# Mixer output projection moved onto the seven-product `Down` scheme, with `Down` given its block range, plain row blocks and bank order as parameters

A Trainium2 kernel in Tile, reviewed for correctness before it was run.

## The reference

~~~python
import jax, jax.numpy as jnp
from jax import lax
import numpy as np
D_MODEL = 1024
BATCH = 1
SEQ = 512
DEPTH = 2
CHUNK = 64
Q_BLOCK = 128
N_BRANCHES = 3
BRANCH_WIDTH = 512
SB_HEADS = 8
SB_HEAD_DIM = BRANCH_WIDTH // SB_HEADS
CONV_CHANNELS = BRANCH_WIDTH
CONV_WIDTH = 31
GLA_HEADS = 4
GLA_KEY_DIM = BRANCH_WIDTH // 2
GLA_VALUE_DIM = BRANCH_WIDTH
GLA_HEAD_K = GLA_KEY_DIM // GLA_HEADS
GLA_HEAD_V = GLA_VALUE_DIM // GLA_HEADS
GLA_GATE_RANK = 16
GLA_GATE_TAU = 16.0
D_FF = 2816
NORM_EPS = 1e-6
IN_WIDTHS = (
    BRANCH_WIDTH, BRANCH_WIDTH, BRANCH_WIDTH,
    2 * CONV_CHANNELS,
    GLA_KEY_DIM, GLA_KEY_DIM, GLA_VALUE_DIM,
    GLA_VALUE_DIM,
    GLA_GATE_RANK,
    N_BRANCHES * D_MODEL,
)
IN_WIDTH = sum(IN_WIDTHS)
kernel_name = "hybrid_stickbreak_conformer_gla_trunk"
def rms_norm(x, g):
    xf = x.astype(jnp.float32)
    y = xf * lax.rsqrt(jnp.mean(xf * xf, axis=-1, keepdims=True) + NORM_EPS)
    return (y * g.astype(jnp.float32)).astype(x.dtype)
def swiglu_ffn(h, w_gate, w_up, w_down):
    return (jax.nn.silu(h @ w_gate) * (h @ w_up)) @ w_down
def stick_breaking_attention(q, k, v):
    b, nh, s, dh = q.shape
    nb = s // Q_BLOCK
    q_blocks = q.reshape(b, nh, nb, Q_BLOCK, dh).transpose(2, 0, 1, 3, 4)
    key_pos = jnp.arange(s)
    scale = dh ** -0.5
    def one_block(args):
        q_blk, blk = args
        z = jnp.einsum('bhqd,bhkd->bhqk', q_blk, k).astype(jnp.float32) * scale
        query_pos = blk * Q_BLOCK + jnp.arange(Q_BLOCK)
        earlier = key_pos[None, :] < query_pos[:, None]
        log_keep = jnp.where(earlier, jax.nn.log_sigmoid(-z), 0.0)
        log_stick = lax.cumsum(log_keep, axis=3, reverse=True) - log_keep
        w = jnp.where(earlier, jnp.exp(jax.nn.log_sigmoid(z) + log_stick), 0.0)
        return jnp.einsum('bhqk,bhkd->bhqd', w.astype(v.dtype), v)
    out = lax.map(one_block, (q_blocks, jnp.arange(nb)))
    return out.transpose(1, 2, 0, 3, 4).reshape(b, nh, s, dh)
def conformer_conv(u_glu, conv_w, conv_b, ln_g, ln_b):
    a, g = jnp.split(u_glu, 2, axis=-1)
    u = a * jax.nn.sigmoid(g)
    y = lax.conv_general_dilated(
        u, conv_w[:, None, :], window_strides=(1,),
        padding=[(CONV_WIDTH - 1, 0)],
        dimension_numbers=('NWC', 'WIO', 'NWC'),
        feature_group_count=CONV_CHANNELS) + conv_b
    yf = y.astype(jnp.float32)
    mu = jnp.mean(yf, axis=-1, keepdims=True)
    var = jnp.mean(jnp.square(yf - mu), axis=-1, keepdims=True)
    yn = (yf - mu) * lax.rsqrt(var + NORM_EPS) * ln_g.astype(jnp.float32) + ln_b.astype(jnp.float32)
    return jax.nn.silu(yn).astype(u.dtype)
def gla_chunked(q, k, v, log_alpha):
    b, s, nh, dk = q.shape
    dv = v.shape[-1]
    n = s // CHUNK
    def to_chunks(t):
        return t.reshape(b, n, CHUNK, nh, t.shape[-1]).transpose(1, 0, 2, 3, 4)
    la_c = to_chunks(log_alpha.astype(jnp.float32))
    decay_to_end = lax.cumsum(la_c, axis=2, reverse=True) - la_c
    chunk_decay = jnp.exp(jnp.sum(la_c, axis=2))
    k_dec = to_chunks(k).astype(jnp.float32) * jnp.exp(decay_to_end)
    q_c = to_chunks(q).astype(jnp.float32) * (dk ** -0.5)
    v_c = to_chunks(v).astype(jnp.float32)
    def step(state, xs):
        q_n, k_n, v_n, lam = xs
        state = lam[..., None] * state + jnp.einsum('bchk,bchv->bhkv', k_n, v_n)
        return state, jnp.einsum('bchk,bhkv->bchv', q_n, state)
    state0 = jnp.zeros((b, nh, dk, dv), jnp.float32)
    _, o = lax.scan(step, state0, (q_c, k_dec, v_c, chunk_decay))
    return o.transpose(1, 0, 2, 3, 4).reshape(b, s, nh, dv).astype(v.dtype)
def hybrid_mixer(h, w_in, conv_w, conv_b, conv_ln_g, conv_ln_b,
                 gla_w_alpha, gla_b_alpha, gla_norm_g, w_branch, w_out):
    b, s, _ = h.shape
    proj = h @ w_in
    offsets = [int(o) for o in np.cumsum(IN_WIDTHS)[:-1]]
    (sb_q, sb_k, sb_v, conv_in, gla_q, gla_k, gla_v, gla_r, gla_lr,
     gate_logits) = jnp.split(proj, offsets, axis=-1)
    def heads(t, nh):
        return t.reshape(b, s, nh, -1)
    sb_out = stick_breaking_attention(
        heads(sb_q, SB_HEADS).transpose(0, 2, 1, 3),
        heads(sb_k, SB_HEADS).transpose(0, 2, 1, 3),
        heads(sb_v, SB_HEADS).transpose(0, 2, 1, 3))
    sb_out = sb_out.transpose(0, 2, 1, 3).reshape(b, s, BRANCH_WIDTH)
    conv_out = conformer_conv(conv_in, conv_w, conv_b, conv_ln_g, conv_ln_b)
    log_alpha = jax.nn.log_sigmoid((gla_lr @ gla_w_alpha + gla_b_alpha).astype(jnp.float32)) / GLA_GATE_TAU
    gla_o = gla_chunked(heads(gla_q, GLA_HEADS), heads(gla_k, GLA_HEADS),
                        heads(gla_v, GLA_HEADS), heads(log_alpha, GLA_HEADS))
    gla_o = rms_norm(gla_o, gla_norm_g.reshape(GLA_HEADS, GLA_HEAD_V))
    gla_out = gla_o.reshape(b, s, GLA_VALUE_DIM) * jax.nn.silu(gla_r)
    branches = jnp.stack([sb_out, conv_out, gla_out], axis=2)
    branch_d = jnp.einsum('bsgw,gwd->bsgd', branches, w_branch)
    gates = jax.nn.sigmoid(gate_logits.reshape(b, s, N_BRANCHES, D_MODEL))
    merged = jnp.sum(gates * branch_d, axis=2)
    return merged @ w_out
def setup_inputs(seed: int = 0) -> dict:
    key = jax.random.key(seed)
    ks = jax.random.split(key, 20)
    def nrm(k, shape, scale):
        return jax.random.normal(k, shape, jnp.float32) * scale
    L, D = DEPTH, D_MODEL
    return {
        "x": nrm(ks[0], (BATCH, SEQ, D), 1.0),
        "norm_pre": 1.0 + nrm(ks[1], (L, 3, D), 0.05),
        "norm_post": 1.0 + nrm(ks[2], (L, 3, D), 0.05),
        "ffn1_w_gate": nrm(ks[3], (L, D, D_FF), D ** -0.5),
        "ffn1_w_up": nrm(ks[4], (L, D, D_FF), D ** -0.5),
        "ffn1_w_down": nrm(ks[5], (L, D_FF, D), D_FF ** -0.5),
        "ffn2_w_gate": nrm(ks[6], (L, D, D_FF), D ** -0.5),
        "ffn2_w_up": nrm(ks[7], (L, D, D_FF), D ** -0.5),
        "ffn2_w_down": nrm(ks[8], (L, D_FF, D), D_FF ** -0.5),
        "w_in": nrm(ks[9], (L, D, IN_WIDTH), D ** -0.5),
        "conv_w": nrm(ks[10], (L, CONV_WIDTH, CONV_CHANNELS), CONV_WIDTH ** -0.5),
        "conv_b": nrm(ks[11], (L, CONV_CHANNELS), 0.02),
        "conv_ln_g": 1.0 + nrm(ks[12], (L, CONV_CHANNELS), 0.05),
        "conv_ln_b": nrm(ks[13], (L, CONV_CHANNELS), 0.02),
        "gla_w_alpha": nrm(ks[14], (L, GLA_GATE_RANK, GLA_KEY_DIM), GLA_GATE_RANK ** -0.5),
        "gla_b_alpha": nrm(ks[15], (L, GLA_KEY_DIM), 0.02),
        "gla_norm_g": 1.0 + nrm(ks[16], (L, GLA_VALUE_DIM), 0.05),
        "w_branch": nrm(ks[17], (L, N_BRANCHES, BRANCH_WIDTH, D), BRANCH_WIDTH ** -0.5),
        "w_out": nrm(ks[18], (L, D, D), D ** -0.5),
    }
def reference(x, norm_pre, norm_post, ffn1_w_gate, ffn1_w_up, ffn1_w_down,
              ffn2_w_gate, ffn2_w_up, ffn2_w_down, w_in, conv_w, conv_b,
              conv_ln_g, conv_ln_b, gla_w_alpha, gla_b_alpha, gla_norm_g,
              w_branch, w_out):
    for l in range(DEPTH):
        h = rms_norm(x, norm_pre[l, 0])
        x = x + 0.5 * rms_norm(swiglu_ffn(h, ffn1_w_gate[l], ffn1_w_up[l], ffn1_w_down[l]), norm_post[l, 0])
        h = rms_norm(x, norm_pre[l, 1])
        m = hybrid_mixer(h, w_in[l], conv_w[l], conv_b[l], conv_ln_g[l], conv_ln_b[l],
                         gla_w_alpha[l], gla_b_alpha[l], gla_norm_g[l], w_branch[l], w_out[l])
        x = x + rms_norm(m, norm_post[l, 1])
        h = rms_norm(x, norm_pre[l, 2])
        x = x + 0.5 * rms_norm(swiglu_ffn(h, ffn2_w_gate[l], ffn2_w_up[l], ffn2_w_down[l]), norm_post[l, 2])
    return x
_drawn_inputs = setup_inputs
def setup_inputs(seed=0):
    import zlib
    import numpy as np
    out = dict(_drawn_inputs(seed))
    spreads = {}
    factors = {'conv_ln_b': 4.672, 'gla_b_alpha': 8.0}
    for name, (base, spread) in spreads.items():
        noise = np.random.default_rng([zlib.crc32(name.encode()), seed]).standard_normal(out[name].shape)
        drawn = base * np.exp(spread * noise) if base else spread * noise
        out[name] = __import__('jax').numpy.asarray(drawn.astype(out[name].dtype))
    for name, factor in factors.items():
        out[name] = (out[name] * factor).astype(out[name].dtype)
    return out
~~~

## The kernel before

This version passed the check below.

Parts that the change does not touch are left out, as marked.

~~~python
from contextlib import ExitStack
import concourse.bass as bass
import concourse.tile as tile
from concourse import mybir
from concourse.masks import make_identity
from concourse._compat import with_exitstack
F32 = mybir.dt.float32
F32R = mybir.dt.float32r
AF = mybir.ActivationFunctionType
ALU = mybir.AluOpType
P = 128
D = 1024
S = 512
NT = S // P
KC = D // P
DFF = 2816
NF = DFF // P
HALF = 512
EPS = 1e-6
HEADS = 8
DH = 64
TAPS = 31
TAIL = 4
SLOTS = {"t": 16, "b": 4, "q": 10, "s": 14}
BANKS = {"pa": 2, "pb": 6}
GH = 4
GDK = 64
GDV = 128
CHUNK = 64
NCH = S // CHUNK
RANK = 16
C_Q, C_K, C_V = 0, 512, 1024
C_A, C_G = 1536, 2048
C_GQ, C_GK, C_GV, C_GR, C_LR, C_GATE = 2560, 2816, 3072, 3584, 4096, 4112
# ... lines 35 to 44 left out
):
    nc = tc.nc
    L = norm_pre.shape[0]
    PSUM = bass.MemoryType.PSUM
    const = ctx.enter_context(tc.tile_pool(name="const", bufs=1))
    resid = ctx.enter_context(tc.tile_pool(name="resid", bufs=1))
    wp = ctx.enter_context(tc.tile_pool(name="wp", bufs=5))
    tp = ctx.enter_context(tc.tile_pool(name="tp", bufs=1))
    gp = ctx.enter_context(tc.tile_pool(name="gp", bufs=2))
    mp = ctx.enter_context(tc.tile_pool(name="mp", bufs=1))
    sm = ctx.enter_context(tc.tile_pool(name="sm", bufs=4))
    psp = ctx.enter_context(tc.tile_pool(name="psp", bufs=1, space=PSUM))
# ... lines 57 to 61 left out
    def slot(name, dt=F32, tag="t"):
        return tp.tile([P, 512], dt, tag=tag, name=name, bufs=SLOTS[tag])
    def bank(n, tag="pb"):
        return psp.tile([P, 512], F32, tag=tag, name=n, bufs=BANKS[tag])
    ident = const.tile([P, P], F32, name="ident")
    make_identity(nc, ident)
    mhalf = const.tile([P, 8], F32, name="mhalf")
    nc.vector.memset(mhalf, -0.5)
    junk = const.tile([P, 512], mybir.dt.bfloat16, name="junk")
    strict = const.tile([P, P], F32, name="strict")
# ... lines 72 to 78 left out
    indic = const.tile([P, 2], F32, name="indic")
# ... lines 80 to 83 left out
    def room(n, dt=F32R):
        cur[n] = resid.tile([P, KC, S], dt, tag=n, name=n)
        return cur[n]
    x_sb = [resid.tile([P, D], F32, name=f"x{i}") for i in range(NT)]
    def load_x(i):
        nc.sync.dma_start(x_sb[i], x_in[0, i * P:(i + 1) * P, :])
    held = [False]
    def split(hi, lo, src):
        pin = pinned if held[0] else lambda x: x
        pin(nc.scalar.copy(hi, src))
        pin(nc.vector.tensor_tensor(lo, src, hi.bitcast(F32), op=ALU.subtract))
    spare = []
    def load_raw(parts):
        if not spare:
            r = wp.tile([P, 5, 512], F32, tag="raw", name="raw", bufs=3)
# ... lines 99 to 103 left out
    def load_w(parts, n):
        raw = load_raw(parts)
        hi = wp.tile([P, 1024], F32R, tag="whi", name="whi")
        lo = wp.tile([P, 1024], F32R, tag="wlo", name="wlo")
        split(hi[:, :n], lo[:, :n], raw[:, :n])
        return hi, lo
    def load_cols(w2d, c0, width=P):
        kc = w2d.shape[0] // P
        n = kc * width
# ... lines 113 to 115 left out
        return v(hi), v(lo)
    def mm_cols(ps, wh, wl, ks=range(KC)):
        for k in ks:
            mm(ps, wh[:, k, :], cur["xh"][:, k, :], start=(k == 0), stop=False)
            mm(ps, wh[:, k, :], cur["xl"][:, k, :], start=False, stop=False)
            mm(ps, wl[:, k, :], cur["xh"][:, k, :], start=False, stop=(k == KC - 1))
    def proj_cols(w2d, c0, name, tag="pb"):
        wh, wl = load_cols(w2d, c0)
        ps = bank(name, tag)
        mm_cols(ps, wh, wl)
        return ps
    def proj_halves(w2d, c0, name, tag):
        wh, wl = load_cols(w2d, c0)
        ps = bank(name, tag)
# ... lines 130 to 133 left out
        yield ps
    def load_kcols(w2d, c0, width):
        out_ = []
        for _ in load_kcols_steps(out_, w2d, c0, width):
            pass
        return out_
    def load_kcols_steps(out_, w2d, c0, width):
        nk = 1024 // width
        v = lambda r: r.rearrange("p (k c) -> p k c", c=width)
        for k0 in range(0, KC, nk):
            hi, lo = load_w([(v, w2d[k0 * P:(k0 + nk) * P, c0:c0 + width].rearrange("(k p) c -> p k c", p=P))], 1024)
            out_ += [(v(hi)[:, k], v(lo)[:, k]) for k in range(nk)]
            yield
    def mm_tok(o, i, w, first=True, half=None):
        t = slice(i * P, (i + 1) * P)
        for k in range(KC):
# ... lines 150 to 155 left out
    def load_g(row):
        g = gp.tile([P, D], F32, tag="g", name="g")
# ... lines 158 to 162 left out
    def rms(srcs):
        ss = sm.tile([P, 2], F32, tag="ss", name="ss")
        for h in range(2):
            nc.scalar.activation(junk, srcs[h], AF.Square, scale=1.0 / 32.0, accum_out=ss[:, h:h + 1])
        ms = sm.tile([P, 1], F32, tag="ms", name="ms")
        nc.vector.tensor_scalar(ms, ss[:, 0:1], ss[:, 1:2], EPS, op0=ALU.add, op1=ALU.add)
        rs = sm.tile([P, 1], F32, tag="rs", name="rs")
        nc.gpsimd.tensor_tensor(rs, ms, mhalf[:, 0:1], op=ALU.pow)
        return rs
    HS = [slice(h * HALF, (h + 1) * HALF) for h in range(2)]
    def pre_norm(i, gB, pooled=(), forms=None):
# ... lines 174 to 178 left out
        for j in range(2):
            if j in pooled:
                nc.scalar.mul(hns[j], hns[j], rs)
            else:
                nc.vector.scalar_tensor_tensor(hns[j], x_sb[i][:, HS[j]], rs, gB[:, HS[j]], op0=ALU.mult, op1=ALU.mult)
        return lambda: arrival(i, hns, forms)
    def arrival(i, hns, forms):
        t = slice(i * P, (i + 1) * P)
        if i == 0:
            room("xh")
            room("xl")
        pts = []
        for j, hn in enumerate(hns):
            pt = bank("pt")
            for k in range(4):
                transpose(pt[:, k * P:(k + 1) * P], hn[:, k * P:(k + 1) * P], ident)
            src = pt.rearrange("p (k t) -> p k t", t=P)
            split(cur["xh"][:, 4 * j:4 * j + 4, t], cur["xl"][:, 4 * j:4 * j + 4, t], src)
            pts.append(src)
        if forms is not None:
            forms.arrive(i, pts)
    class Hand:
        def __init__(self, i, banks, sums, gpost, gpre, factor):
            self.i, self.banks, self.sums, self.gpost, self.gpre, self.factor = i, banks, sums, gpost, gpre, factor
            self.src, self.tn, self.hns = list(banks), [None, None], []
        def x(self, h):
            return x_sb[self.i][:, HS[h]]
        def sum(self, h):
            if self.sums is not None:
                self.src[h] = self.sums(self.i, h, self.banks[h])
        def square(self, h, second=False):
            if h == 0:
                self.ss = sm.tile([P, 2], F32, tag="ss", name="ss")
            pinned(nc.scalar.activation(junk, self.x(h) if second else self.src[h], AF.Square, scale=1.0 / 32.0,
                                        accum_out=self.ss[:, h:h + 1]))
        def mean(self):
            ms = sm.tile([P, 1], F32, tag="ms", name="ms")
            pinned(nc.vector.tensor_scalar(ms, self.ss[:, 0:1], self.ss[:, 1:2], EPS, op0=ALU.add, op1=ALU.add))
            self.rs = sm.tile([P, 1], F32, tag="rs", name="rs")
            nc.gpsimd.tensor_tensor(self.rs, ms, mhalf[:, 0:1], op=ALU.pow)
        def scaled(self, h):
            self.tn[h] = slot("tn", tag="s")
            pinned(nc.vector.scalar_tensor_tensor(self.tn[h], self.src[h], self.factor, self.gpost[:, HS[h]],
                                                  op0=ALU.mult, op1=ALU.mult))
        def half(self, h):
            self.sum(h)
            self.square(h)
            self.scaled(h)
        def add(self):
            for h in range(2):
                pinned(nc.vector.scalar_tensor_tensor(self.x(h), self.tn[h], self.rs, self.x(h),
                                                      op0=ALU.mult, op1=ALU.add))
            for h in range(2 if self.gpre is not None else 0):
                self.square(h, True)
        def normal(self):
            self.hns += [slot("hn", tag="b") for h in range(2)]
            for h, hn in enumerate(self.hns):
                pinned(nc.vector.scalar_tensor_tensor(hn, self.x(h), self.rs, self.gpre[:, HS[h]],
                                                      op0=ALU.mult, op1=ALU.mult))
    def load_rows(w2d, k):
        return load_w([(lambda r: r, w2d[k * P:(k + 1) * P, :])], 1024)
    def mm_out(o, t, sh, sl, wh, wl, st=False, en=False):
        mm(o, sh[:, t], wh, start=st, stop=False, skip_group_check=True)
        mm(o, sh[:, t], wl, start=False, stop=False, skip_group_check=True)
        mm(o, sl[:, t], wh, start=False, stop=en, skip_group_check=True)
    def out_proj(w2d, nk, stat, tail, finish, upcoming, early, head=None):
        ld = lambda k: load_rows(w2d, k)
        fresh = head is None
        if fresh:
            banks = [[bank(f"o{i}{h}", "pb" if i < 3 else "pa") for h in range(2)] for i in range(NT)]
        else:
            banks, rest = head
        def mms(i, h, k, sh, sl, wh, wl):
            mm_out(banks[i][h], slice(i * P, (i + 1) * P), sh, sl, wh[:, HS[h]], wl[:, HS[h]],
                   fresh and k == 0, k == nk - 1)
        for k in range(nk - tail if fresh else 0):
            wh, wl = ld(k)
            sh, sl = stat(k)
            for i in range(NT):
                for h in range(2):
                    mms(i, h, k, sh, sl, wh, wl)
        if fresh:
            rest = [(k, ld(k), stat(k)) for k in range(nk - tail, nk)]
        def token(i):
            for h in range(2):
                for k, (wh, wl), (sh, sl) in rest:
                    mms(i, h, k, sh, sl, wh, wl)
        if early is None:
            for i in range(NT):
                token(i)
                finish(i, banks[i])
            return None
        held[0] = True
        a, b, c, d = [finish(i, banks[i]) for i in range(NT)]
        forms = finish(None, None)
        w, steps = early()
        next(steps)
        token(0)
# ... lines 277 to 282 left out
        a.mean()
        b.sum(1)
        a.normal()
        b.square(1)
# ... lines 287 to 294 left out
        arrival(0, a.hns, forms)
        for k, (wh, wl), (sh, sl) in rest:
            for h in range(2):
                mms(NT - 1, h, k, sh, sl, wh, wl)
        next(steps)
        b.normal()
        for _ in steps:
            pass
        c.add()
        d.sum(0)
        d.sum(1)
        held[0] = False
        def second():
            held[0] = True
            arrival(1, b.hns, forms)
            held[0] = False
# ... lines 311 to 319 left out
            d.normal()
        upcoming.extend((None, second, lambda: arrival(2, c.hns, forms), lambda: arrival(3, d.hns, forms)))
        return w
    class Forms:
        def __init__(self):
            self.first = []
            self.raw = None
            self.parts = {}
        def arrive(self, i, pts):
# ... lines 329 to 339 left out
            for c in range(2):
# ... lines 341 to 344 left out
                for j, n in enumerate(("T3", "T4")):
                    nc.vector.tensor_tensor(self.raw[n][c][:, :, tok], t2, first[j][:, k], op=ALU.add)
        def finish(self, n):
            tag = "b" if n == "T4" else "s"
            hi = [slot(n + "h", F32R, tag).rearrange("p (k t) -> p k t", k=2) for c in range(2)]
# ... lines 350 to 361 left out
    PRODUCTS = (("B11", 0), ("T3", 2), ("T2", 0), ("B21", 1), ("T1", 0), ("T4", 2), ("B22", 0))
    PLACES = (0, 1, 0, 2, 4, 3, 2)
    AHEAD = 6
    def block_tiles(w0, w1, fs, forms, hid, between):
# ... lines 366 to 373 left out
        def load(u):
            r = wp.tile([P, 5, 512], F32, tag="raw", name="raw", bufs=3)
# ... lines 376 to 391 left out
        def prepare(g):
# ... lines 393 to 401 left out
            if g % 2 == 0:
                ring[g // 2] = [wp.tile([P, 1024], F32R, tag=t, name=t).rearrange("p (f c) -> p f c", f=2)
                                for t in ("whi", "wlo")]
            copy(ring[g // 2][0][:, g % 2], r[:, PLACES[j]])
            if g % 2 and j:
                low(g - 1, g)
            elif g % 2 or j == 6:
                low(g, g)
        def product(g):
            u, j = divmod(g, 7)
            name, b = PRODUCTS[j]
            if j == 0:
                banks[u] = [bank(x) for x in "ABC"]
                cps[u] = gp.tile([P, D], F32, tag="g", name="cp")
            ps = banks[u][b][:, H0]
            hi, lo = (t[:, g % 2].rearrange("p (k c) -> p k c", c=P) for t in ring[g // 2])
            first = j in (0, 1, 3)
            for k, (fh, fl) in enumerate(forms.form(name)):
                for m, (a, b_) in enumerate(((hi, fh), (hi, fl), (lo, fh))):
                    mm(ps, a[:, k], b_, start=(first and k == 0 and m == 0), stop=False, skip_group_check=True)
        def parts(u):
            cp = cps[u]
            return [cp[:, x * 256:(x + 1) * 256] for x in range(4)], hid[fs[u]], banks[u]
        def taken(g):
            u, j = divmod(g, 7)
# ... lines 427 to 444 left out
                sub(u2, C[:, H0], u2)
                sub(u4, p7, u4)
            if j == 6:
                tt(h, cps[u][:, 512:1024], h, ALU.mult)
        for g in range(-AHEAD, n + 1):
            between(g)
            f = g + AHEAD
            if f % 7 == 0 and f < n:
                if f == 0:
                    load(0)
                if f // 7 + 1 < len(fs):
                    load(f // 7 + 1)
            if 0 < g:
                taken(g - 1)
            if 0 <= g < n:
                product(g)
            if f < n:
                prepare(f)
            if 0 < g:
                summed(g - 1)
    class Down:
        F0, NP = 2, 8
        R1, R2 = slice(256, 512), slice(0, 256)
        PER = NP // 2
        ORDER = (("A12", ((1, 0),), "B"), ("A11", ((0, 0),), "A"), ("S3", ((0, 1), (1, 1)), "C"),
                 ("S2", ((0, 0),), "A"), ("A22", ((1, 0),), "C"), ("S1", ((1, 1),), "A"), ("S4", ((1, 1),), "A"))
        AHEAD = 4
        MIDDLE, LAST = (0, 1), (18, 19, 20, 21)
        def __init__(self, wd, hid):
            self.wd, self.hid = wd, hid
            self.ready = {}
            self.s1 = None
            self.next = 0
            self.raw = {}
            self.plan()
        def pairs(self):
            self.s1 = [slot("S1", tag="q").rearrange("p (k t) -> p k t", k=2) for c in range(self.PER)]
        def sum_tokens(self, f, n):
            k = f - self.F0 - self.NP
            if not 0 <= k < self.NP:
                return
            a, b = self.hid[k + self.F0], self.hid[f]
            if n == 0:
                pinned(nc.vector.tensor_tensor(self.s1[k // 2][:, k % 2], a[:, self.R2], b[:, self.R2], op=ALU.add))
            else:
                pinned(nc.vector.tensor_tensor(a[:, self.R2], a[:, self.R1], a[:, self.R2], op=ALU.add))
        def plan(self):
            self.steps = [(j, c) for j in range(6) for c in range(self.PER)]
            self.steps += [(None, f) for f in self.MIDDLE]
            self.steps += [(6, c) for c in range(self.PER)]
            self.end = len(self.steps)
            self.steps += [(None, f) for f in self.LAST]
        def of(self, p):
            j, c = self.steps[p]
            if j is None:
                return [self.hid[c]]
            f0 = self.F0 + 2 * c
            a, b = ([self.hid[f0 + n + q] for q in range(2)] for n in (0, self.NP))
            return {"A11": lambda: [x[:, self.R1] for x in a], "S3": lambda: [x[:, self.R2] for x in a],
                    "S2": lambda: [x[:, self.R1] for x in a], "A12": lambda: [x[:, self.R1] for x in b],
                    "S4": lambda: [x[:, self.R1] for x in b], "A22": lambda: [x[:, self.R2] for x in b],
                    "S1": lambda: [self.s1[c].rearrange("p k t -> p (k t)")]}[self.ORDER[j][0]]()
        def load(self, p):
            j, c = self.steps[p]
            if j is None:
                self.raw[p] = load_raw([(lambda r: r, self.wd[c * P:(c + 1) * P, :])])
                return
            raws = []
            for half, h in self.ORDER[j][1]:
                r0 = (self.F0 + 2 * c + half * self.NP) * P
                raws.append(load_raw([(lambda r: r.rearrange("p (k c) -> p k c", k=2),
                                       self.wd[r0:r0 + 2 * P, HS[h]].rearrange("(k p) c -> p k c", p=P))]))
            self.raw[p] = raws
        def sums(self, p):
# ... lines 519 to 522 left out
            name, raws = self.ORDER[j][0], self.raw[p]
            tt = lambda o, a, b, op: pinned(nc.vector.tensor_tensor(o, a, b, op=op))
            kept = None if j < 2 else self.kept[:, 2 * c:2 * c + 2, :].rearrange("p k c -> p (k c)")
            src = raws[0]
            if name == "S3":
# ... lines 528 to 534 left out
            if name == "S4":
                for q, x in enumerate(self.of(p)):
                    tt(x, x, self.hid[self.F0 + 2 * c + q][:, self.R1], ALU.add)
            if name == "S1":
                pinned(nc.vector.scalar_tensor_tensor(src, kept, -1.0, raws[0], op0=ALU.mult, op1=ALU.subtract))
# ... lines 540 to 542 left out
        def parts(self, p):
            j, c = self.steps[p]
            sh, sl = (slot(x, F32R, "s") for x in ("dh", "dl"))
            hi, lo = (wp.tile([P, 1024], F32R, tag=t, name=t) for t in ("whi", "wlo"))
            of, src = self.of(p), self.raw.pop(p)
            n = 512 // len(of)
            cut = [slice(q * n, (q + 1) * n) for q in range(len(of))]
            for q, x in zip(cut, of):
                pinned(nc.scalar.copy(sh[:, q], x))
            pinned(nc.scalar.copy(hi, src))
            for q, x in zip(cut, of):
                pinned(nc.vector.tensor_tensor(sl[:, q], x, sh[:, q].bitcast(F32), op=ALU.subtract))
            pinned(nc.vector.tensor_tensor(lo, src, hi.bitcast(F32), op=ALU.subtract))
            self.ready[p] = sh, sl, hi, lo
        def ahead(self):
            p = self.next
            if p == 0:
                self.sums(0)
            if p + 1 < len(self.steps):
                self.sums(p + 1)
            if p < len(self.steps):
                self.parts(p)
            self.next += 1
        def product(self, p):
            j, c = self.steps[p]
            sh, sl, hi, lo = self.ready.pop(p)
            if j is None:
                for i, h in ((0, 1), (1, 1), (0, 0), (1, 0), (2, 0), (3, 0), (2, 1), (3, 1)):
                    mm_out(self.out[i][h], slice(i * P, (i + 1) * P), sh, sl, hi[:, HS[h]], lo[:, HS[h]],
                           st=(c == self.MIDDLE[0] and i < 2 and h == 1))
                return
            b = self.banks[self.ORDER[j][2]]
            for q in range(2):
                w = slice(q * 512, (q + 1) * 512)
                for i in range(2):
                    t = slice(q * 256 + i * P, q * 256 + (i + 1) * P)
                    mm_out(b[i], t, sh, sl, hi[:, w], lo[:, w], st=(q == 0 and c == 0 and j < 3))
        def run(self, late):
            c0, d0, c1, d1, b0, b1 = (bank(n) for n in ("oC", "oD", "oC", "oD", "oB", "oB"))
            a0, a1 = (bank("oA", "pa") for i in range(2))
            self.banks = {"A": (a0, a1), "B": (b0, b1), "C": (c0, c1), "D": (d0, d1)}
            self.out = [[c0, d0], [c1, d1], [b0, a0], [b1, a1]]
            self.kept, taps = room("xh", F32), room("xl", F32)
            p1, p7, self.u2, self.u4 = ([taps[:, n + i, :] for i in range(2)] for n in (0, 2, 4, 6))
            def tap(o, b):
                for i in range(2):
                    pinned(nc.scalar.copy(o[i], self.banks[b][i]))
            while self.next < self.AHEAD:
                self.ahead()
            for p in range(self.end):
                j, c = self.steps[p]
                self.product(p)
                self.ahead()
                if c != self.PER - 1:
                    continue
                if j == 1:
                    tap(p1, "A")
                if j == 2:
                    tap(p7, "C")
                if j == 3:
                    tap(self.u2, "A")
                    late()
                if j == 5:
                    tap(self.u4, "A")
                    for i in range(2):
                        pinned(nc.vector.tensor_tensor(self.u4[i], p7[i], self.u4[i], op=ALU.subtract))
                    self.p1 = [slot("p1") for i in range(2)]
                    for i in range(2):
                        pinned(nc.scalar.copy(self.p1[i], p1[i]))
            while self.next < len(self.steps):
                self.ahead()
            rest = []
            for p in range(self.end, len(self.steps)):
                sh, sl, hi, lo = self.ready[p]
                rest.append((self.steps[p][1], (hi, lo), (sh, sl)))
            return self.out, rest
        def sum(self, i, h, bank_):
            tt = lambda o, a, b, op: pinned(nc.vector.tensor_tensor(o, a, b, op=op))
            if i >= 2 and h == 0:
                tt(self.p1[i - 2], bank_, self.p1[i - 2], ALU.add)
                return self.p1[i - 2]
            if i >= 2:
                return bank_
            o = (self.u2 if h == 0 else self.u4)[i]
            tt(o, bank_, o, ALU.subtract if h == 0 else ALU.add)
            return o
    def ffn_weights(wg, wu):
        w = [], []
        def steps():
            yield from load_kcols_steps(w[0], wg, 0, 256)
            yield from load_kcols_steps(w[1], wu, 0, 256)
        return w, steps()
    def mixer_weights(W):
        w = []
        return w, load_kcols_steps(w, W, C_V, 512)
    def ffn(wg, wu, wd, weights, forms, arrive, finish, upcoming, early, late, begin):
        if begin is None:
            wgt, wut = weights
        else:
            wgt = load_kcols(wg, 0, 256)
            begin(0)
# ... lines 644 to 646 left out
        hk = []
        hid = [None] * NF
        def silu_up(i, pf):
            h = slot("ht", tag="s")
            nc.scalar.activation(h[:, 0:256], pf[:, 0:256], AF.Silu)
            nc.vector.tensor_tensor(h[:, 0:256], pf[:, 256:512], h[:, 0:256], op=ALU.mult)
            hk.append(h)
        for i in range(NT):
            pf = bank("pf", "pb")
            mm_tok(pf[:, 0:256], i, wgt)
            if i + 1 < NT:
# ... lines 658 to 662 left out
        def between(g):
            if g == -6:
                sides.append(load_cols(wg, 2 * P))
                forms.finish("T3")
            if g == -5:
                silu_up(NT - 1, pf)
                sides.append(load_cols(wu, 2 * P))
                pg = bank("pg")
                mm_cols(pg, *sides[0])
                for f in range(2):
                    pt = bank("pth", "pa")
                    for i in range(NT):
                        transpose(pt[:, i * P:(i + 1) * P], hk[i][:, f * P:(f + 1) * P], ident)
                    pts.append(pt)
                pu = bank("pu")
                mm_cols(pu, *sides[1])
                pts.extend((pg, pu))
            if g == -4:
                forms.finish("T2")
            if g == -2:
                forms.finish("T1")
                for f in range(2):
                    hid[f] = slot("hid", tag="q")
                    pinned(nc.scalar.copy(hid[f], pts[f]))
            if g == -1:
                hid[2] = slot("hid")
                pinned(nc.scalar.activation(hid[2], pts[2], AF.Silu))
            if g == 0:
                forms.finish("T4")
            if g == 1:
                pinned(nc.vector.tensor_tensor(hid[2], pts[3], hid[2], op=ALU.mult))
                for f in range(3, NF):
                    hid[f] = slot("hid", tag="t" if f < 18 else "q")
                down.pairs()
            u, j = divmod(g, 7)
            if j in (2, 4) and u > 0:
                down.sum_tokens(fs[u - 1], j // 4)
            if g in (n - 5, n - 3, n - 1):
                down.ahead()
        sides = []
        spare.clear()
        fs = list(range(3, NF))
        n = 7 * len(fs)
        down = Down(wd, hid)
        block_tiles(wg, wu, fs, forms, hid, between)
        head = down.run(late)
        return out_proj(wd, NF, None, TAIL, lambda i, b: finish(i, b, down.sum), upcoming, early, head)
    def mixer(l, wv, arrive, finish, upcoming, early):
        W = w_in[l]
        NR = TAPS + 3
        cwr = mp.tile([P, 512], F32, tag="row", name="cwr")
        nc.sync.dma_start(cwr[0:TAPS], conv_w[l])
        nc.sync.dma_start(cwr[TAPS:TAPS + 1], conv_b[l].unsqueeze(0))
        nc.sync.dma_start(cwr[TAPS + 1:TAPS + 2], conv_ln_g[l].unsqueeze(0))
        nc.sync.dma_start(cwr[TAPS + 2:TAPS + 3], conv_ln_b[l].unsqueeze(0))
        wal = mp.tile([RANK + 1, 256], F32, tag="wal", name="wal")
        nc.sync.dma_start(wal[0:RANK], gla_w_alpha[l])
        nc.sync.dma_start(wal[RANK:RANK + 1], gla_b_alpha[l].unsqueeze(0))
        vcat = []
        for i in range(NT):
            pv = bank("pv", "pb")
            mm_tok(pv, i, wv, half=arrive[i + 1] if i + 1 < NT else None)
            row = []
            for j in range(2):
                v = slot("v", F32R).rearrange("p (h a d) -> p h a d", a=2, d=DH)
                split(v[:, :, 0, :], v[:, :, 1, :],
                      pv[:, j * 256:(j + 1) * 256].rearrange("p (h d) -> p h d", d=DH))
                row.append(v)
            vcat.append(row)
        cw = mp.tile([P, 4, NR], F32, tag="cw", name="cw")
        pc = bank("pc")
        for c in range(4):
            transpose(pc[:, c * NR:(c + 1) * NR], cwr[0:NR, c * P:(c + 1) * P], ident[:NR, :NR])
        nc.vector.tensor_copy(cw, pc[:, :4 * NR].rearrange("p (c r) -> p c r", r=NR))
        qk = {}
        def qk_pair(p, tag):
            for which, c0 in (("q", C_Q), ("k", C_K)):
                ps = None
                for ps in proj_halves(W, c0 + p * P, which, tag):
                    if ps is None:
                        yield
                for hh in range(2):
                    r = slice(hh * DH, (hh + 1) * DH)
                    if which == "q":
                        qs = slot("qs", F32R, "q")
# ... lines 748 to 750 left out
                        qk["q", 2 * p + hh] = qs
                    else:
                        kh, kl = slot("kh", F32R, "q"), slot("kl", F32R, "q")
                        nc.scalar.copy(kh[0:DH], ps[r])
# ... lines 755 to 759 left out
        later = mp.tile([P, 512], F32, tag="row", name="later")
# ... lines 761 to 765 left out
        GROUPS = ((0,), (1,), (2, 3))
        ROWS = ((3,), (2, 0), (1,))
        def att_scores(h):
# ... lines 769 to 771 left out
            for row in ROWS:
                z = bank("z")
                off = 0
                place = []
# ... lines 776 to 871 left out
        lam = mp.tile([P, 2, NCH], F32, tag="lam", name="lam")
# ... lines 873 to 1015 left out
        def branch_split(tiles, tag):
# ... lines 1017 to 1021 left out
            return r
        def gates(g, src, done):
            for d in range(0, KC, 2):
                wb = load_branch(g, d)
# ... lines 1026 to 1037 left out
        gnB = mp.tile([P, 512], F32, tag="row", name="gnB")
# ... lines 1039 to 1051 left out
        def gla_step(n, po, state):
# ... lines 1053 to 1061 left out
            st = mp.tile([P, 2, GDV], F32, tag="st", name="st", bufs=2)
# ... lines 1063 to 1079 left out
        def gla_norm(i, po):
            ms = sm.tile([P, GH], F32, tag="gms", name="gms")
# ... lines 1082 to 1085 left out
            rs = sm.tile([P, GH], F32, tag="grs", name="grs")
            rsqrt_eps(rs, ms, GH)
            on = slot("on", tag="s")
            for h in range(GH):
                hs = slice(h * GDV, (h + 1) * GDV)
                nc.vector.scalar_tensor_tensor(on[:, hs], pcs[h], rs[:, h:h + 1], sgr[i][:, hs],
                                               op0=ALU.mult, op1=ALU.mult)
            return on
        def gla_turn(i, on):
            pt = bank("gt")
            for c in range(4):
                transpose(pt[:, c * P:(c + 1) * P], on[:, c * P:(c + 1) * P], ident)
# ... lines 1098 to 1100 left out
        for i in range(NT):
            po = [bank("po", "pa") for _ in range(2)]
            state = gla_step(2 * i, po, state)
            if turn is not None:
                gla_turn(*turn)
            state = gla_step(2 * i + 1, po, state)
# ... lines 1107 to 1114 left out
        def ln_tokens(i):
            t = slice(i * P, (i + 1) * P)
            pt = bank("ct", "pa")
            for c in range(4):
                transpose(pt[:, c * P:(c + 1) * P], ys[c][:, t], ident)
            bs = sm.tile([P, 6], F32, tag="bs", name="bs")
            nc.vector.bn_stats(bs, pt)
            mv = sm.tile([P, 2], F32, tag="mv", name="mv")
            nc.vector.bn_aggr(mv, bs)
            rs = sm.tile([P, 1], F32, tag="rs", name="rsc")
# ... lines 1125 to 1127 left out
        def ln_back(i):
            if not cb:
                cb.extend(bank(f"cb{c}") for c in range(4))
            for c in range(4):
                transpose(cb[c][:, i * P:(i + 1) * P], yn[i][:, c * P:(c + 1) * P], ident)
        for u_ in range(KC):
            next(gla_gates)
            conv_taps(10)
            if u_ == 3:
                ln_tokens(0)
                ln_tokens(1)
            if u_ == 4:
                ln_back(0)
                ln_back(1)
                ln_tokens(2)
                ln_tokens(3)
            if u_ == 5:
                ln_back(2)
                ln_back(3)
                for c in range(4):
                    g_, b_ = cw[:, c, TAPS + 1:TAPS + 2], cw[:, c, TAPS + 2:TAPS + 3]
                    s_ = slot("cs", tag="s")
                    nc.scalar.activation(s_, cb[c], AF.Sigmoid, scale=g_, bias=b_)
                    nc.vector.tensor_scalar(ys[c], cb[c], g_, b_, op0=ALU.mult, op1=ALU.add)
                    nc.vector.tensor_tensor(ys[c], ys[c], s_, op=ALU.mult)
                cv = branch_split(ys, "s")
        merged = []
        def merge(d):
            tag = "t" if d < 4 else "q"
            mh, ml = slot("mh", F32R, tag), slot("ml", F32R, tag)
            split(mh, ml, acc[d])
            merged.append((mh, ml))
        for _ in gates(1, cv, merge):
            pass
        return out_proj(w_out[l], KC, lambda k: merged[k], TAIL, finish, upcoming, early)
    load_x(0)
    g0 = load_g(norm_pre[0, 0])
    forms = form0 = Forms()
    arrive = [pre_norm(0, g0, forms=forms)]
    def begin(n):
        if n == 0:
            load_x(1)
            arrive.append(pre_norm(1, g0, forms=form0))
        else:
            load_x(2)
            load_x(3)
            arrive.extend(pre_norm(i, g0, forms=form0) for i in (2, 3))
    weights = None
    subs = [(l, s) for l in range(L) for s in range(3)]
    for idx, (l, s) in enumerate(subs):
        norms = []
        def late():
            norms.append(load_g(norm_post[l, s]))
            if idx + 1 < len(subs):
                norms.append(load_g(norm_pre[subs[idx + 1][0], subs[idx + 1][1]]))
        if s == 1:
            late()
        upcoming = []
        here, forms = forms, Forms() if s != 0 else None
        ahead = forms
        def finish(i, banks, sums=None, ahead=ahead):
            if i is None:
                return ahead
            hand = Hand(i, banks, sums, norms[0], norms[1] if len(norms) > 1 else None, 1.0 if s == 1 else 0.5)
            if len(norms) > 1:
                return hand
# ... lines 1194 to 1197 left out
            for h in range(2):
                nc.sync.dma_start(out[0, i * P:(i + 1) * P, HS[h]], x_sb[i][:, HS[h]])
        early = None
        if idx + 1 < len(subs):
            l1, s1 = subs[idx + 1]
            early = ((lambda: ffn_weights(f1g[l1], f1u[l1])), (lambda: mixer_weights(w_in[l1])),
                     (lambda: ffn_weights(f2g[l1], f2u[l1])))[s1]
        if s == 0:
            weights = ffn(f1g[l], f1u[l], f1d[l], weights, here, arrive, finish, upcoming, early, late,
                          begin if idx == 0 else None)
        elif s == 1:
            weights = mixer(l, weights, arrive, finish, upcoming, early)
        else:
            weights = ffn(f2g[l], f2u[l], f2d[l], weights, here, arrive, finish, upcoming, early, late, None)
        arrive = upcoming
_INS = ["x", "norm_pre", "norm_post", "ffn1_w_gate", "ffn1_w_up", "ffn1_w_down",
        "ffn2_w_gate", "ffn2_w_up", "ffn2_w_down", "w_in", "conv_w", "conv_b",
        "conv_ln_g", "conv_ln_b", "gla_w_alpha", "gla_b_alpha", "gla_norm_g",
        "w_branch", "w_out"]
_OUTS = [((1, S, D), "float32")]
def kernel(**inputs):
# ... lines 1219 to 1225 left out
    for name in _INS:
        a = _np.ascontiguousarray(inputs[name])
        arrays[f"in_{name}_dram"] = a
        args.append(nc.dram_tensor(f"in_{name}_dram", a.shape, _mybir.dt.from_np(a.dtype), kind="ExternalInput").ap())
    for i, (shape, dtype) in enumerate(_OUTS):
        dt = _mybir.dt.from_np(_np.dtype(dtype))
        args.append(nc.dram_tensor(f"out_{i}_dram", shape, dt, kind="ExternalOutput").ap())
# ... lines 1233 to 1237 left out
~~~

## The change

The mixer's closing `w_out` product used a plain three-matmul split over all eight K blocks. The change sends it through `Down`, the Strassen-Winograd form that already serves the FFN down projection. Row blocks 0 to 3 of `acc` go through the seven products, with one chunk per product, and blocks 4 to 7 stay plain. With no middle blocks, the D banks are opened by the first plain block inside `run`, and `out_proj` skips that contribution later. Token sums are made as each merged block arrives, and one step is prepared before the gates finish.

~~~diff
--- before.py
+++ after.py
@@ -246,10 +246,12 @@
         fresh = head is None
         if fresh:
             banks = [[bank(f"o{i}{h}", "pb" if i < 3 else "pa") for h in range(2)] for i in range(NT)]
         else:
-            banks, rest = head
+            banks, rest, done = head
         def mms(i, h, k, sh, sl, wh, wl):
+            if not fresh and k == done and i < 2 and h == 1:
+                return
             mm_out(banks[i][h], slice(i * P, (i + 1) * P), sh, sl, wh[:, HS[h]], wl[:, HS[h]],
                    fresh and k == 0, k == nk - 1)
         for k in range(nk - tail if fresh else 0):
             wh, wl = ld(k)
@@ -462,17 +464,16 @@
                 prepare(f)
             if 0 < g:
                 summed(g - 1)
     class Down:
-        F0, NP = 2, 8
         R1, R2 = slice(256, 512), slice(0, 256)
-        PER = NP // 2
         ORDER = (("A12", ((1, 0),), "B"), ("A11", ((0, 0),), "A"), ("S3", ((0, 1), (1, 1)), "C"),
                  ("S2", ((0, 0),), "A"), ("A22", ((1, 0),), "C"), ("S1", ((1, 1),), "A"), ("S4", ((1, 1),), "A"))
         AHEAD = 4
-        MIDDLE, LAST = (0, 1), (18, 19, 20, 21)
-        def __init__(self, wd, hid):
+        def __init__(self, wd, hid, f0, np, middle, last):
             self.wd, self.hid = wd, hid
+            self.F0, self.NP, self.PER = f0, np, np // 2
+            self.MIDDLE, self.LAST = middle, last
             self.ready = {}
             self.s1 = None
             self.next = 0
             self.raw = {}
@@ -576,10 +577,11 @@
                 w = slice(q * 512, (q + 1) * 512)
                 for i in range(2):
                     t = slice(q * 256 + i * P, q * 256 + (i + 1) * P)
                     mm_out(b[i], t, sh, sl, hi[:, w], lo[:, w], st=(q == 0 and c == 0 and j < 3))
-        def run(self, late):
-            c0, d0, c1, d1, b0, b1 = (bank(n) for n in ("oC", "oD", "oC", "oD", "oB", "oB"))
+        def run(self, late, order=("C0", "D0", "C1", "D1", "B0", "B1")):
+            got = {n: bank("o" + n[0]) for n in order}
+            c0, d0, c1, d1, b0, b1 = (got[n] for n in ("C0", "D0", "C1", "D1", "B0", "B1"))
             a0, a1 = (bank("oA", "pa") for i in range(2))
             self.banks = {"A": (a0, a1), "B": (b0, b1), "C": (c0, c1), "D": (d0, d1)}
             self.out = [[c0, d0], [c1, d1], [b0, a0], [b1, a1]]
             self.kept, taps = room("xh", F32), room("xl", F32)
@@ -608,15 +610,19 @@
                         pinned(nc.vector.tensor_tensor(self.u4[i], p7[i], self.u4[i], op=ALU.subtract))
                     self.p1 = [slot("p1") for i in range(2)]
                     for i in range(2):
                         pinned(nc.scalar.copy(self.p1[i], p1[i]))
+                    if not self.MIDDLE:
+                        sh, sl, hi, lo = self.ready[self.end]
+                        for i in range(2):
+                            mm_out(self.out[i][1], slice(i * P, (i + 1) * P), sh, sl, hi[:, HS[1]], lo[:, HS[1]], st=True)
             while self.next < len(self.steps):
                 self.ahead()
             rest = []
             for p in range(self.end, len(self.steps)):
                 sh, sl, hi, lo = self.ready[p]
                 rest.append((self.steps[p][1], (hi, lo), (sh, sl)))
-            return self.out, rest
+            return self.out, rest, None if self.MIDDLE else self.LAST[0]
         def sum(self, i, h, bank_):
             tt = lambda o, a, b, op: pinned(nc.vector.tensor_tensor(o, a, b, op=op))
             if i >= 2 and h == 0:
                 tt(self.p1[i - 2], bank_, self.p1[i - 2], ALU.add)
@@ -702,9 +708,9 @@
         sides = []
         spare.clear()
         fs = list(range(3, NF))
         n = 7 * len(fs)
-        down = Down(wd, hid)
+        down = Down(wd, hid, 2, 8, (0, 1), (18, 19, 20, 21))
         block_tiles(wg, wu, fs, forms, hid, between)
         head = down.run(late)
         return out_proj(wd, NF, None, TAIL, lambda i, b: finish(i, b, down.sum), upcoming, early, head)
     def mixer(l, wv, arrive, finish, upcoming, early):
@@ -1150,17 +1156,19 @@
                     nc.scalar.activation(s_, cb[c], AF.Sigmoid, scale=g_, bias=b_)
                     nc.vector.tensor_scalar(ys[c], cb[c], g_, b_, op0=ALU.mult, op1=ALU.add)
                     nc.vector.tensor_tensor(ys[c], ys[c], s_, op=ALU.mult)
                 cv = branch_split(ys, "s")
-        merged = []
+        down = Down(w_out[l], acc, 0, 2, (), (4, 5, 6, 7))
+        down.pairs()
         def merge(d):
-            tag = "t" if d < 4 else "q"
-            mh, ml = slot("mh", F32R, tag), slot("ml", F32R, tag)
-            split(mh, ml, acc[d])
-            merged.append((mh, ml))
+            for n in range(2):
+                down.sum_tokens(d, n)
+            if d == KC - 2:
+                down.ahead()
         for _ in gates(1, cv, merge):
             pass
-        return out_proj(w_out[l], KC, lambda k: merged[k], TAIL, finish, upcoming, early)
+        head = down.run(lambda: None, ("B0", "B1", "C0", "C1", "D0", "D1"))
+        return out_proj(w_out[l], KC, None, TAIL, lambda i, b: finish(i, b, down.sum), upcoming, early, head)
     load_x(0)
     g0 = load_g(norm_pre[0, 0])
     forms = form0 = Forms()
     arrive = [pre_norm(0, g0, forms=forms)]
~~~

## The check

The check is the build for the chip, then a run in the instruction-level simulator with its race detector on. The run must end, and the outputs must be finite and agree with the reference within bounds. The ways it can end:

A. it passes
B. a data race: two accesses to the same memory (SBUF, PSUM or DRAM) that nothing orders, a PSUM bank conflict among them
C. a semaphore race: a wait that different increments can meet, or an increment or clear that is not ordered with a wait and can change what the wait sees
D. deadlock or hang: instructions wait on each other for ever, whether the build finds the cycle, the simulator stops, or the run times out
E. NaN or inf turns up in an output or on the way
F. wrong values: finite, but they differ from the reference by more than the check allows
G. a read of memory that was never written or still holds another tile's data, or an access out of bounds
H. the build refuses the kernel: no space, an operand or instruction that the hardware rules do not allow, or a check of the builder such as low-precision accumulation
I. the chip stops the program with an error

## The review, before the run

**Step plan.** With `PER = 1` the steps are A12, A11, S3, S2, A22, S1, S4 as p = 0..6. `end` is 7, and plain blocks 4..7 are p = 7..10. `merge(6)` runs `ahead()` once, which is sums 0 and 1 and parts 0. Both have j < 2, so `self.kept` is not needed before `run` creates it. `run` then prepares up to p = 3.

**D banks.** After product 5 and its `ahead()`, `next` is 10, so `self.ready[self.end]` (p = 7) exists. The added `mm_out(..., st=True)` opens d0 and d1 with block 4. The test `k == done and i < 2 and h == 1` then drops exactly that contribution from `mms`, and blocks 5..7 accumulate. A, B and C are opened by j = 1, 0, 2. Each output is a full bank, so per the Trainium skill's PSUM page a start flag clears only its own group. In the FFN `done` is None, so nothing is skipped. Safe.

**Token operands.** `sum_tokens` acts for d = 2 and 3 only, each time after the two `acc` blocks it reads are final, and fills both halves of the one S1 tile. A11's parts (p = 1) are traced before `sums(3)` can rewrite `a[:, R1]`. A12's parts (p = 0) come before `sums(6)` rewrites `b[:, R1]`. Safe.

**Space.**
- Four prepared steps hold 8 of 14 "s" slots and 4 of 5 `whi`/`wlo` buffers; `cv` frees its slots when the gates end.
- The banks are 6 "pb" plus 2 "pa", as in the FFN.
- S1 takes one "q" slot and `p1` two "t" slots, where the old mh/ml took eight of each.
- `room("xh")` and `room("xl")` are called after the last gate product is traced. `arrival(0)` reclaims them after tokens 0 and 1 have taken u2 and u4, an order the FFN already exercises.

**Weight operands: least trusted.** `ahead()` calls `self.sums(p + 1)` before `self.parts(p)`. With four chunks, neighbouring steps touch different slices `self.kept[:, 2 * c:2 * c + 2, :]`. With `PER = 1`, S3 (p = 2) and S2 (p = 3) are adjacent and share slice 0.

Some lines of `sums` are not shown, but the visible algebra constrains them:
- S3 loads B12 and B22. S2 loads only B11.
- S1 forms `-kept - B22`, which must equal B11 - B12. So by then kept is B12 - B22 - B11.
- Only S3 sees B12, so S3 must leave B12 - B22 in kept. S2 must then subtract B11, in place.
- The output signs agree: `u4 = p7 - u4` and `bank - u2` need S3's weight to be B12 - B22, exactly the first value of kept.

The natural code is therefore `src = kept` for S3, and the variable `src`, defaulting to `raws[0]`, suggests such a reassignment. Then `ahead()` at p = 2 runs `sums(3)`, which turns kept into B12 - B22 - B11. Only afterwards does `parts(2)` split that same memory into S3's hi/lo weights.

The S3 product would carry an extra -(A11 + A21)·B11. It enters bank C and, through p7, u4, so both column halves of tokens 0..255 are wrong by order one. Tile follows trace order faithfully, so there is no race, hang or NaN. The post-norm keeps the values finite.

This is closed only if the unseen lines copy S3's difference into a separate raw buffer. That would cost an extra pass the author had no reason to pay with four chunks. The later pairs are safe on the same reasoning: A22 and S1 read kept without needing to change it.

**Numerics otherwise.** One level of the scheme with hi/lo splitting already passes in the FFN over a longer K.

Chances: A 24%, B 1%, C 0.5%, D 4%, E 0.5%, F 66%, G 2%, H 2%, I 0%.

Forecast: F

## The result

The version gave wrong values.

~~~text
output 0 (1, 512, 1024): relative error 4.577e-01 (under 2e-2 is asked for); farthest at (0, 12, 504): -0.8027210235595703 for 5.509682655334473
~~~

## The repair

A later version passed the same check. Against the failing version:

~~~diff
--- before.py
+++ after.py
@@ -517,27 +517,31 @@
                                        self.wd[r0:r0 + 2 * P, HS[h]].rearrange("(k p) c -> p k c", p=P))]))
             self.raw[p] = raws
         def sums(self, p):
             self.load(p)
             j, c = self.steps[p]
             if j is None:
                 return
             name, raws = self.ORDER[j][0], self.raw[p]
             tt = lambda o, a, b, op: pinned(nc.vector.tensor_tensor(o, a, b, op=op))
-            kept = None if j < 2 else self.kept[:, 2 * c:2 * c + 2, :].rearrange("p k c -> p (k c)")
+            kept = last = None
+            if j >= 2:
+                at = lambda n: self.kept[:, n:n + 2, :].rearrange("p k c -> p (k c)")
+                last = at(2 * c)
+                kept = at(2) if self.PER == 1 and j > 2 else last
             src = raws[0]
             if name == "S3":
                 tt(kept, raws[0], raws[1], ALU.subtract)
                 src = kept
             if name == "S2":
                 for q, x in enumerate(self.of(p)):
                     tt(x, self.s1[c][:, q], x, ALU.add)
-                tt(kept, kept, raws[0], ALU.subtract)
+                tt(kept, last, raws[0], ALU.subtract)
                 src = kept
             if name == "S4":
                 for q, x in enumerate(self.of(p)):
                     tt(x, x, self.hid[self.F0 + 2 * c + q][:, self.R1], ALU.add)
             if name == "S1":
                 pinned(nc.vector.scalar_tensor_tensor(src, kept, -1.0, raws[0], op0=ALU.mult, op1=ALU.subtract))
             if name == "A22":
                 tt(src, kept, raws[0], ALU.add)
             self.raw[p] = src
~~~

## Which parts matter

Each of these was run through the same check:

- only the part of the repair at lines 526 to 526 (from `kept = None if j < 2 else self.kept[:, 2 * c:2 * c + 2, :].rearrange("`) of the failing version: read memory that it had not written, or went out of bounds ("RuntimeError: Attempt to read data for sbuf tensor xh_7652 (id: 963) accessed memory that's potentially conflicting with /   - xh_3954 (line 85, id: 470)")

## Why

**The fault.** Weight sums are traced one step ahead of the split that consumes them. `ahead()` calls `self.sums(p + 1)` and only then `self.parts(p)`. A result held by reference until its split must therefore survive the next step's `sums`.

S3 and S2 both work in `kept`, the slice `self.kept[:, 2 * c:2 * c + 2, :]`. The context and removed lines of the repair's diff show the code that the first listing left out:

- S3 does `tt(kept, raws[0], raws[1], ALU.subtract)` and `src = kept`, so `self.raw[2]` is the slice itself, holding B12 - B22.
- S2 does `tt(kept, kept, raws[0], ALU.subtract)` in place, giving B12 - B22 - B11.

**Why it bites only in the mixer.** In the FFN `PER` is 4. S3 occupies p = 8..11 and S2 p = 12..15. The first S2 sum is traced in `ahead()` at p = 11 and rewrites slice 0, which S3 split at p = 8. Each slice has been split well before it changes.

The mixer passes `np = 2`, so `PER` is 1 and `c` is always 0. S3 is p = 2 and S2 is p = 3. `ahead()` at p = 2 traces `sums(3)`, which overwrites slice 0. It then traces `parts(2)`, which splits that slice into the `hi` and `lo` weights of S3.

**The arithmetic.** The S3 product becomes (A11 + A21)·(B12 - B22 - B11), with an extra -(A11 + A21)·B11. It is accumulated in the C banks.

- `tap(p7, "C")` copies the error into `p7`, and from there it enters `u4`.
- C is also the left column half of `self.out` for tokens 0..255, and `sum` adds `u4` to the right half.

Both halves of the first 256 tokens are therefore wrong in each mixer. The farthest element reported, (0, 12, 504), lies among those tokens. The accesses are ordered as traced, so the run ends with finite values and a relative error of 4.577e-01.

**The repair.** Two changes act together:

- The new selection gives S3 `at(0)` and, when `PER == 1` and `j > 2`, gives the later steps `at(2)`.
- `tt(kept, last, raws[0], ALU.subtract)` makes S2 read S3's difference from `at(0)` and write its own to `at(2)`.

Nothing writes `at(0)` between S3's sum and S3's split. A22 and S1 then read S2's difference from `at(2)`, as `kept + B21` and `-kept - B22` require. This cures the arithmetic. For `PER` of 4, `kept` and `last` are the same slice, so the FFN path is unchanged. No line of the repair is unrelated.

**The run of a part.** With only the selection at line 526 replaced, S2 still evaluates `tt(kept, kept, ...)`, now reading `at(2)` before anything in this tile has written it. The simulator refused it because those bytes still belonged to an earlier `xh` tile. The selection alone is therefore not enough. The other line alone was not run; by the code it names `last`, which would not exist.

**Not settled.** The size 4.577e-01 was not derived from the extra term, and no run isolated the S3 product. Since the full repair passes and touches only this slice choice, nothing else in the change needs blaming.

## On a chip

Yes, a chip would form the same wrong S3 product: the overwrite is traced before the split that reads it, so correctly ordered execution produces it every time. This rests on the code of `ahead` and `sums`; no run on a chip is shown.

## The review in hindsight

The review found the fault and chose the right letter. The deciding step was setting `self.sums(p + 1)` before `self.parts(p)` against `PER = 1`, where S3 and S2 become neighbours on slice 0. It then used the signs of S1 and the output sums to infer that S3 leaves B12 - B22 in `kept` and S2 subtracts B11 there. The context and removed lines of the repair's diff confirm that inference, including `src = kept`.

One small flaw is the statement "This is closed only if the unseen lines copy S3's difference into a separate raw buffer". The repair shows a cheaper way out, with S2 writing its result to a second slice of `kept` and no extra pass. That did not affect the forecast.

## What to carry to other kernels

When a software-pipelined routine is given a smaller trip count, recompute the distance between steps that update one buffer in place, and compare it with how far ahead the producer is traced. A pipeline that was safe with four chunks per product can overwrite an operand before its reader when there is only one.
The race detector did not report this, because traced order was itself wrong. When moving a result to a new place, check each operand that shares its name: the selection alone moved S2's input along with its output, and led to a read of bytes still owned by an earlier tile.
